# Overlap changes at the start of the expert loop: split first weight refill, later overflow slot table, delayed loads and Pool work

A Trainium2 kernel in raw Bass, reviewed for correctness before it was run.

## The reference

~~~python
import math
import jax, jax.numpy as jnp
from jax import lax
import numpy as np
D_MODEL = 1024
BATCH = 1
SEQ = 512
DEPTH = 1
D_ATTN = 512
HEAD_DIM = 64
N_ATTN_HEADS = D_ATTN // HEAD_DIM
D_CONV = D_MODEL - D_ATTN
N_CONV_GROUPS = D_CONV // 64
CONV_WIDTH = 3
Q_BLOCK = 128
D_IN_PROJ = 3 * D_ATTN + 3 * D_CONV
N_GROUPS = 4
EXPERTS_PER_GROUP = 8
N_EXPERTS = N_GROUPS * EXPERTS_PER_GROUP
TOP_K_IN_GROUP = 2
D_EXPERT = 256
DEEPNORM_ALPHA = (2.0 * DEPTH) ** 0.25
DEEPNORM_BETA = (8.0 * DEPTH) ** -0.25
N_ADA = 6
LN_EPS = 1e-5
kernel_name = "hybrid_stickbreak_shortconv_hmoe_deepnorm_adaln"
def _layer_norm(x, g, b):
    xf = x.astype(jnp.float32)
    mu = jnp.mean(xf, axis=-1, keepdims=True)
    var = jnp.mean(jnp.square(xf - mu), axis=-1, keepdims=True)
    y = (xf - mu) * lax.rsqrt(var + LN_EPS)
    return (y * g.astype(jnp.float32) + b.astype(jnp.float32)).astype(x.dtype)
def _stick_breaking_attention(q, k, v):
    seq = q.shape[2]
    scale = HEAD_DIM ** -0.5
    outs = []
    for blk in range(seq // Q_BLOCK):
        start = blk * Q_BLOCK
        end = start + Q_BLOCK
        qb = q[:, :, start:end].astype(jnp.float32)
        kb = k[:, :, :end].astype(jnp.float32)
        vb = v[:, :, :end]
        z = jnp.einsum('bhqd,bhkd->bhqk', qb, kb) * scale
        t_pos = start + jnp.arange(Q_BLOCK)
        s_pos = jnp.arange(end)
        causal = s_pos[None, :] < t_pos[:, None]
        log_stay = jnp.where(causal, jax.nn.log_sigmoid(-z), 0.0)
        log_stay_after = lax.cumsum(log_stay, axis=3, reverse=True) - log_stay
        a = jnp.where(causal, jnp.exp(jax.nn.log_sigmoid(z) + log_stay_after), 0.0)
        outs.append(jnp.einsum('bhqk,bhkd->bhqd', a.astype(vb.dtype), vb))
    return jnp.concatenate(outs, axis=2)
def _causal_depthwise_conv(u, w):
    seq = u.shape[1]
    up = jnp.pad(u, ((0, 0), (CONV_WIDTH - 1, 0), (0, 0)))
    return sum(w[kk][None, None, :] * up[:, kk:kk + seq] for kk in range(CONV_WIDTH))
def _hierarchical_moe(h, w_rg, b_rg, w_re, b_re, w_gate, w_up, w_down):
    t = h.shape[0]
    hf = h.astype(jnp.float32)
    group_logits = hf @ w_rg.astype(jnp.float32) + b_rg.astype(jnp.float32)
    group_probs = jax.nn.softmax(group_logits, axis=-1)
    g_prob, g_idx = lax.top_k(group_probs, 1)
    exp_logits = (hf @ w_re.astype(jnp.float32) + b_re.astype(jnp.float32))
    exp_logits = exp_logits.reshape(t, N_GROUPS, EXPERTS_PER_GROUP)
    sel_logits = jnp.take_along_axis(exp_logits, g_idx[:, :, None], axis=1)[:, 0]
    sel_probs = jax.nn.softmax(sel_logits, axis=-1)
    top_p, top_i = lax.top_k(sel_probs, TOP_K_IN_GROUP)
    top_w = top_p / jnp.sum(top_p, axis=-1, keepdims=True) * g_prob
    in_group = jnp.sum(jax.nn.one_hot(top_i, EXPERTS_PER_GROUP, dtype=jnp.float32)
                       * top_w[:, :, None], axis=1)
    combine = jax.nn.one_hot(g_idx[:, 0], N_GROUPS, dtype=jnp.float32)[:, :, None] \
        * in_group[:, None, :]
    combine = combine.astype(h.dtype)
    w_gate = w_gate.reshape(N_GROUPS, EXPERTS_PER_GROUP, D_MODEL, D_EXPERT)
    w_up = w_up.reshape(N_GROUPS, EXPERTS_PER_GROUP, D_MODEL, D_EXPERT)
    w_down = w_down.reshape(N_GROUPS, EXPERTS_PER_GROUP, D_EXPERT, D_MODEL)
    y = jnp.zeros_like(h)
    for g in range(N_GROUPS):
        hid = jax.nn.silu(jnp.einsum('td,edf->tef', h, w_gate[g])) \
            * jnp.einsum('td,edf->tef', h, w_up[g])
        y = y + jnp.einsum('tef,te,efd->td', hid, combine[:, g], w_down[g])
    return y
def setup_inputs(seed: int = 0) -> dict:
    key = jax.random.key(seed)
    ks = jax.random.split(key, 20)
    f32 = jnp.float32
    d = D_MODEL
    x = jax.random.normal(ks[0], (BATCH, SEQ, d), f32)
    c = jax.random.normal(ks[1], (BATCH, d), f32)
    w_ada = jax.random.normal(ks[2], (DEPTH, d, N_ADA * d), f32) * (0.1 * d ** -0.5)
    ada_noise = 0.01 * jax.random.normal(ks[3], (DEPTH, N_ADA, d), f32)
    gate_bias = jnp.array([0.0, 0.0, 1.0, 0.0, 0.0, 1.0], f32)[None, :, None]
    b_ada = (ada_noise + gate_bias).reshape(DEPTH, N_ADA * d)
    w_in = jax.random.normal(ks[4], (DEPTH, d, D_IN_PROJ), f32) * d ** -0.5
    conv_w = jax.random.normal(ks[5], (DEPTH, CONV_WIDTH, D_CONV), f32) * CONV_WIDTH ** -0.5
    w_out = jax.random.normal(ks[6], (DEPTH, d, d), f32) * (d ** -0.5 * DEEPNORM_BETA)
    ln1_g = 1.0 + 0.01 * jax.random.normal(ks[7], (DEPTH, d), f32)
    ln1_b = 0.01 * jax.random.normal(ks[8], (DEPTH, d), f32)
    w_router_group = jax.random.normal(ks[9], (DEPTH, d, N_GROUPS), f32) * d ** -0.5
    b_router_group = 0.01 * jax.random.normal(ks[10], (DEPTH, N_GROUPS), f32)
    w_router_expert = jax.random.normal(ks[11], (DEPTH, d, N_EXPERTS), f32) * d ** -0.5
    b_router_expert = 0.01 * jax.random.normal(ks[12], (DEPTH, N_EXPERTS), f32)
    w_gate = jax.random.normal(ks[13], (DEPTH, N_EXPERTS, d, D_EXPERT), f32) * d ** -0.5
    w_up = jax.random.normal(ks[14], (DEPTH, N_EXPERTS, d, D_EXPERT), f32) * d ** -0.5
    w_down = jax.random.normal(ks[15], (DEPTH, N_EXPERTS, D_EXPERT, d), f32) \
        * (D_EXPERT ** -0.5 * DEEPNORM_BETA)
    ln2_g = 1.0 + 0.01 * jax.random.normal(ks[16], (DEPTH, d), f32)
    ln2_b = 0.01 * jax.random.normal(ks[17], (DEPTH, d), f32)
    return {"x": x, "c": c, "w_ada": w_ada, "b_ada": b_ada, "w_in": w_in,
            "conv_w": conv_w, "w_out": w_out, "ln1_g": ln1_g, "ln1_b": ln1_b,
            "w_router_group": w_router_group, "b_router_group": b_router_group,
            "w_router_expert": w_router_expert, "b_router_expert": b_router_expert,
            "w_gate": w_gate, "w_up": w_up, "w_down": w_down,
            "ln2_g": ln2_g, "ln2_b": ln2_b}
def reference(x, c, w_ada, b_ada, w_in, conv_w, w_out, ln1_g, ln1_b,
              w_router_group, b_router_group, w_router_expert, b_router_expert,
              w_gate, w_up, w_down, ln2_g, ln2_b):
    bsz, seq, d = x.shape
    for l in range(DEPTH):
        ada = (jax.nn.silu(c) @ w_ada[l] + b_ada[l]).reshape(bsz, N_ADA, d)
        shift1, scale1, gate1, shift2, scale2, gate2 = [ada[:, i][:, None, :] for i in range(N_ADA)]
        h = x * (1.0 + scale1) + shift1
        proj = h @ w_in[l]
        q, k, v, cb, cc, cx = jnp.split(
            proj, np.cumsum([D_ATTN, D_ATTN, D_ATTN, D_CONV, D_CONV]).tolist(), axis=-1)
        to_heads = lambda t: t.reshape(bsz, seq, N_ATTN_HEADS, HEAD_DIM).transpose(0, 2, 1, 3)
        attn = _stick_breaking_attention(to_heads(q), to_heads(k), to_heads(v))
        attn = attn.transpose(0, 2, 1, 3).reshape(bsz, seq, D_ATTN)
        conv = cb * _causal_depthwise_conv(cc * cx, conv_w[l])
        mix = jnp.concatenate([attn, conv], axis=-1) @ w_out[l]
        x = _layer_norm(DEEPNORM_ALPHA * x + gate1 * mix, ln1_g[l], ln1_b[l])
        h2 = (x * (1.0 + scale2) + shift2).reshape(bsz * seq, d)
        moe = _hierarchical_moe(h2, w_router_group[l], b_router_group[l],
                                w_router_expert[l], b_router_expert[l],
                                w_gate[l], w_up[l], w_down[l]).reshape(bsz, seq, d)
        x = _layer_norm(DEEPNORM_ALPHA * x + gate2 * moe, ln2_g[l], ln2_b[l])
    return x
_drawn_inputs = setup_inputs
def setup_inputs(seed=0):
    import zlib
    import numpy as np
    out = dict(_drawn_inputs(seed))
    spreads = {}
    factors = {'ln1_g': 4.21,
     'ln1_b': 4.394,
     'b_router_group': 8.0,
     'b_router_expert': 7.73,
     'ln2_g': 5.714,
     'ln2_b': 5.744}
    for name, (base, spread) in spreads.items():
        noise = np.random.default_rng([zlib.crc32(name.encode()), seed]).standard_normal(out[name].shape)
        drawn = base * np.exp(spread * noise) if base else spread * noise
        out[name] = __import__('jax').numpy.asarray(drawn.astype(out[name].dtype))
    for name, factor in factors.items():
        out[name] = (out[name] * factor).astype(out[name].dtype)
    return out
~~~

## The kernel before

This version passed the check below.

Parts that the change does not touch are left out, as marked.

~~~python
from contextlib import ExitStack
import concourse.bass as bass
from concourse import mybir
F32 = mybir.dt.float32
BF16 = mybir.dt.bfloat16
I32 = mybir.dt.int32
U32 = mybir.dt.uint32
ALU = mybir.AluOpType
ACT = mybir.ActivationFunctionType
AX = mybir.AxisListType.X
P = 128
D = 1024
T = 512
KC = D // P
TC = T // P
DA = 512
HD = 64
NH = DA // HD
NF = DA // P
CONV_W = 3
NG, EPG = 4, 8
NE = NG * EPG
FE = 256
NADA = 6
EPS = 1e-5
ALPHA = 2.0 ** 0.25
BIG = 1e30
GPAD = 8
NR = GPAD + NE
SLOTS = 64
HALF = NE // 2
NPAIR = NE // 2
NOVB = 16
NOVP = NOVB // 2
NCOL = NPAIR + NOVP
RING = 3
LAST0 = (NPAIR + RING - 1) // RING
SKIP = 4096
CW = 256
W_BUFS, ADA_BUFS = 2, 3
NADACH = NADA * D // CW
ADA1 = 2 * D // CW
COLS = [(0, 2), (2, 2), (4, 2), (6, 2)]
GRP = 6
Q, K_, V_, CB, CC, CX = (n * DA // CW for n in range(6))
W_ORDER = [K_ + 1, V_, V_ + 1, CC, CX, CB, CC + 1, CX + 1, CB + 1]
TURNS = "WW" + 9 * "A" + "W" + 3 * "A" + "W" + 3 * "A" + 2 * "W" + "A" + 3 * "W"
# ... lines 48 to 50 left out
SEQ = stage_order()
assert len(SEQ) == len(W_ORDER) + NADACH - ADA1
CONV_OUT = [(kind, f) for g in range(2) for kind in ("cc", "cx", "cb") for f in (2 * g, 2 * g + 1)]
NOWHERE = 1024
OVT = 256
QROW = {3: 0, 2: 512, 0: 896, 1: 1024}
KROW = {0: 0, 1: 512, 3: 896, 2: 1024}
ZW = 1280
NPH = NH // 2
def layer_kernel(nc, x, c, w_ada, b_ada, w_in, conv_w, w_out, ln1_g, ln1_b, w_router_group,
# ... lines 61 to 63 left out
    with ctx:
# ... lines 65 to 67 left out
        def sem(name):
            return ctx.enter_context(nc.semaphore(name))
        KB = 1024
        EXP_B = 24 * KB
# ... lines 72 to 148 left out
        def rtm(name, shape, dt=F32):
# ... lines 150 to 152 left out
            o = rt[0]
            rt[0] += n * (2 if dt == BF16 else 4)
            assert rt[0] <= REST + 28 * KB
            return at(name, shape, o, dt)
# ... lines 157 to 160 left out
        not_g = rtm("not_g", [P, TC, NG])
        t32 = rtm("t32", [P, TC, NE])
        oh = rtm("oh", [P, 2, TC, NE])
        rowhot = rtm("rowhot", [P, 8, P], BF16)
        oh_t = at("oh_t", [P, 2, TC, NE], rt[0] - 2 * 8 * P)
        colhot = rtm("colhot", [P, 8, 3, NPAIR], BF16)
        colhot_ov = rtm("colhot_ov", [P, 8, 3, NOVP], BF16)
        mb = rtm("mb", [P, TC, NE], BF16)
        cum = [rtm(f"cum{n}", [P, 16 + NE]) for n in range(2)]
        g4 = rtm("g4", [P, 2, TC, NG])
        sc = rtm("sc", [P, 20, 2, TC])
        ps = ctx.enter_context(nc.psum_tensor("ps", [P, 8, 512], F32))
        flat = ps.rearrange("p b n -> p (b n)")
        h2_dram = nc.dram_tensor("h2_dram", [T, D], F32, kind="Internal").ap()
        y_dram = nc.dram_tensor("y_dram", [2 * T, D], F32, kind="Internal").ap()
        ld_c, ld_b24, ld_cw, ld_br1, ld_g1, ld_b1, ld_wr, ld_br, ld_wo, ld_g2 = (
            sem(n) for n in ("ld_c", "ld_b24", "ld_cw", "ld_br1", "ld_g1", "ld_b1", "ld_wr", "ld_br", "ld_wo", "ld_g2"))
        ld_w = [sem(f"ld_w{n}") for n in range(W_BUFS)]
        ld_ada_rest = [sem(f"ld_ada_rest{n}") for n in range(ADA_BUFS)]
        ld_ada = [[sem(f"ld_ada{c}{h}") for h in range(2)] for c in range(len(COLS))]
        ld_x, ld_first = ([sem(f"{n}{c}") for c in range(len(COLS))] for n in ("ld_x", "ld_first"))
        ld_gu = [[sem(f"ld_gu{u}{e}") for e in range(2)] for u in range(RING)]
        ld_dn = [[sem(f"ld_dn{u}{e}") for e in range(2)] for u in range(RING)]
        ld_y = [[sem(f"ld_y{i}{k}") for k in range(2)] for i in range(TC)]
        st_h2 = [sem(f"st_h2{n}") for n in range(2)]
        gathered = [sem(f"gathered{u}") for u in range(RING)]
        ov_gathered, xg_clear = sem("ov_gathered"), sem("xg_clear")
        scattered = [sem(f"scattered{u}") for u in range(RING)]
        ov_ld = sem("ov_ld")
        st_out = sem("st_out")
        fills, consts = sem("fills"), sem("consts")
        exp_c, cs_ready = sem("exp_c"), sem("cs_ready")
        ada_done, cols_done = sem("ada_done"), sem("cols_done")
        cw_done, cw_ev = sem("cw_done"), sem("cw_ev")
        xt_done, xt_ev, ht_done = sem("xt_done"), sem("xt_ev"), sem("ht_done")
        proj_done, proj_ev = sem("proj_done"), sem("proj_ev")
        conv_done, conv_ev = sem("conv_done"), sem("conv_ev")
        z_done, stay_done, take_done = sem("z_done"), sem("stay_done"), sem("take_done")
        stay_masked, take_masked, scan_done = sem("stay_masked"), sem("take_masked"), sem("scan_done")
        prob_done, probt_done, probt_ev = sem("prob_done"), sem("probt_done"), sem("probt_ev")
        av_done, av_ev = sem("av_done"), sem("av_ev")
        row_done, row_ev, rows_ready, scaled = sem("row_done"), sem("row_ev"), sem("rows_ready"), sem("scaled")
        out_done, mixg_done, var_done, rstd_done = sem("out_done"), sem("mixg_done"), sem("var_done"), sem("rstd_done")
        h2_done, h2t_done, h2t_ev, logit_done = sem("h2_done"), sem("h2t_done"), sem("h2t_ev"), sem("logit_done")
        gsub_done, gexp_done, esub_done, eexp_done = sem("gsub_done"), sem("gexp_done"), sem("esub_done"), sem("eexp_done")
        mb_done, pos_done, hot_done, tab_done, slots_ready = (
            sem("mb_done"), sem("pos_done"), sem("hot_done"), sem("tab_done"), sem("slots_ready"))
        flag_ready = sem("flag_ready")
        pads = sem("pads")
        shift_done, normed = sem("shift_done"), sem("normed")
        x1_done, pool_did, dve_did = sem("x1_done"), sem("pool_did"), sem("dve_did")
        xe_done, xe_ev, gu_done, silu_done, hid_done = (
            sem("xe_done"), sem("xe_ev"), sem("gu_done"), sem("silu_done"), sem("hid_done"))
        tr_done, tr_ev, dn_done, y_ev = sem("tr_done"), sem("tr_ev"), sem("dn_done"), sem("y_ev")
        xe_half, xe_half_ev = sem("xe_half"), sem("xe_half_ev")
        diag_done, summed = sem("diag_done"), sem("summed")
        centred, divided, fin_done = sem("centred"), sem("divided"), [sem(f"fin_done{i}") for i in range(TC)]
        def wait(eng, s, n):
            if not isinstance(n, int) or n > 0:
                eng.wait_ge(s, n)
        def w_cols(i):
            return slice(i * CW, (i + 1) * CW)
        def acc_of(i):
            return acc_rows[:, w_cols(i - ADA1)]
        def conv_before(kind, f):
            return CONV_OUT.index((kind, f)) + 1
        ROW_BANK = (0, 1, 2, 3, 0, 1, 6, 7)
        PROJ_USED = [8, 12, 16]
# ... lines 229 to 255 left out
        def _(sp):
# ... lines 257 to 260 left out
            def load_cols(c):
                k, m = COLS[c]
                rows = w_ada[0].rearrange("(p k) n -> p k n", k=KC)
                for half in range(2):
                    ks = slice(half * KC // 2, (half + 1) * KC // 2)
                    for s in range(2):
                        sp.dma_start(ada_in[c][:, ks, s], rows[:, ks, s * D + k * P:s * D + (k + m) * P]
                                     ).then_inc(ld_ada[c][half], 16)
            def load_first(c):
                k, m = COLS[c]
# ... lines 271 to 284 left out
            for what in SEQ:
                kind, i = what
                buf, ld, before_it = stage_of(what)
                if before_it > 0:
                    released(sp, ("w", W_ORDER[w_at[what] - W_BUFS]) if kind == "w" else ("ada", i - ADA_BUFS))
                elif kind == "w":
                    sp.wait_ge(ada_done, 1)
                elif i - ADA1 < 2:
                    sp.wait_ge(ada_done, 2)
                src = w_ada[0].rearrange("(p k) n -> p k n", k=KC) if kind == "ada" else \
                    w_in[0].rearrange("(k p) n -> p k n", p=P)
                sp.dma_start(buf[:], src[:, :, w_cols(i)]).then_inc(ld, 16)
            sp.wait_ge(ada_done, len(COLS) + NADACH - ADA1 - 1)
            sp.dma_start(w_r[:, :, 0:NG], w_router_group[0].rearrange("(p k) g -> p k g", k=KC)).then_inc(ld_wr, 16)
# ... lines 299 to 301 left out
            sp.dma_start(wo[:], w_out[0].rearrange("(k p) n -> p k n", p=P)).then_inc(ld_wo, 16)
            def load_gu(u, e, ex):
                for g, w in enumerate((w_gate, w_up)):
                    src = w[0, bass.ds(ex, 1)].rearrange("o (p k) f -> p (o k) f", k=KC)
                    sp.dma_start(w_gu[u][e][:, g], src).then_inc(ld_gu[u][e], 16)
            def load_dn(u, e, ex):
                src = w_down[0, bass.ds(ex, 1)].rearrange("o (a p) n -> p (o a) n", p=P)
                sp.dma_start(w_dn[u][e][:], src).then_inc(ld_dn[u][e], 16)
            sp.wait_ge(row_done, 6)
            sp.wait_ge(ada_done, len(COLS) + NADACH - ADA1)
            for j in range(RING):
                if j == 1:
                    sp.wait_ge(av_done, NH // 2)
                    sp.wait_ge(conv_ev, len(CONV_OUT))
                if j == 2:
                    sp.wait_ge(out_done, 2 * TC)
                for e in range(2):
                    if (j, e) == (2, 1):
                        sp.wait_ge(logit_done, TC)
                    load_gu(j, e, j + e * HALF)
                    if (j, e) == (2, 1):
                        for n in range(2):
                            sp.wait_ge(st_h2[n], 32)
                    if (j, e) != (0, 1):
                        load_dn(j, e, j + e * HALF)
            sp.wait_ge(row_done, 8)
            load_dn(0, 1, HALF)
            def refill(i, u, first=False):
                j3 = RING * i - RING + u
                sp.wait_ge(gu_done, 2 * j3 + 1)
                load_gu(u, 0, RING * i + u)
                if not first:
                    sp.wait_ge(dn_done, 2 * j3)
                    load_dn((u - 1) % RING, 1, RING * i + u - 1 + HALF)
                sp.wait_ge(gu_done, 2 * j3 + 2)
                load_gu(u, 1, RING * i + u + HALF)
                sp.wait_ge(dn_done, 2 * j3 + 1)
                load_dn(u, 0, RING * i + u)
            for u in range(RING):
                refill(1, u, first=u == 0)
            with sp.Fori(2, NPAIR // RING) as i:
                for u in range(RING):
                    refill(i, u)
            refill(NPAIR // RING, 0)
            sp.wait_ge(dn_done, NE - 2 * RING)
            load_dn(0, 1, NPAIR - 1 + HALF)
            sp.wait_ge(flag_ready, 1)
            more = sp.value_load(flag[0:1, 0:1], min_val=0, max_val=NOVB)
            with sp.If(more > 0):
                with sp.Fori(0, NOVP) as j:
                    sp.wait_ge(dn_done, NE + 2 * j)
                    for e in range(2):
                        ex = sp.value_load(blk_exp[0:1, bass.ds(j + e * NOVP, 1)], min_val=0, max_val=NE - 1)
                        for g, w in enumerate((w_gate, w_up)):
                            sp.dma_start(w_gu[0][e][:, g], w[0, bass.ds(ex, 1)].rearrange("o (p k) f -> p (o k) f", k=KC)
                                         ).then_inc(ov_ld, 16)
                        sp.dma_start(w_dn[0][e][:], w_down[0, bass.ds(ex, 1)].rearrange("o (a p) n -> p (o a) n", p=P)
                                     ).then_inc(ov_ld, 16)
                sp.wait_ge(scattered[0], 16 * (LAST0 + NOVP))
            sp.wait_ge(dn_done, NE - 3)
            sp.dma_start(g2r[:], ln2_g[0].partition_broadcast(P)).then_inc(ld_g2, 16)
# ... lines 363 to 381 left out
        def _(pool):
# ... lines 383 to 392 left out
            g.iota(highv[:], [[0, 2], [2 * P, TC]], base=0, channel_multiplier=0, allow_small_or_imprecise_dtypes=True)
            pool.wait_ge(fills, 5)
            g.affine_select(out=ident[:], in_=ident[:], compare_op=ALU.not_equal, fill=1.0, base=0,
                            pattern=[[-1, P]], channel_multiplier=1).then_inc(consts, 1)
            g.affine_select(out=before[:], in_=ones_b[:], compare_op=ALU.is_gt, fill=0.0, base=0,
                            pattern=[[1, P]], channel_multiplier=-1)
            g.memset(block_end[:], 0.0).then_inc(consts, 1)
            pool.wait_ge(consts, 2)
            for i in range(TC):
                end = QROW[i] + (i + 1) * P
                g.memset(block_end[:, end - 1:end], 1.0).then_inc(consts, 1)
            pool.wait_ge(ada_done, len(COLS))
            for n in range(2):
                g.memset(stay[n][:, ZW:ZW + 1], 1.0).then_inc(consts, 1)
# ... lines 407 to 413 left out
            for h in range(NH):
                pool.wait_ge(stay_done, h + 1)
                mask(stay[h % 2], 1.0, stay_masked)
                pool.wait_ge(take_done, h + 1)
                mask(prob[h % 2], 0.0, take_masked)
            pool.wait_ge(rows_ready, 1)
            g.tensor_scalar(g1r[:], g1r[:], ALPHA, None, ALU.mult).then_inc(scaled, 1)
            g.tensor_scalar(b1r[:], b1r[:], ALPHA, None, ALU.mult).then_inc(scaled, 1)
            def inv_std(n):
                pool.wait_ge(var_done, n + 1)
                g.tensor_tensor(rstd[:, n:n + 1], var_e[:, n:n + 1], mh[:], ALU.pow).then_inc(rstd_done, 1)
            def x1_rows(i):
                pool.wait_ge(scaled, 2)
                pool.wait_ge(normed, i + 1)
                g.tensor_tensor(xs[:, i], xs[:, i], g1r[:], ALU.mult).then_inc(pool_did, 1)
                pool.wait_ge(pool_did, i + 1)
                g.tensor_tensor(xs[:, i], xs[:, i], b1r[:], ALU.add).then_inc(x1_done, 1)
            def gather(j, buf, sem_done):
                g.indirect_dma_start(out=buf[:], out_offset=None, in_=h2_dram,
                                     in_offset=bass.IndirectOffsetOnAxis(ap=slot_tok[:, j:j + 1], axis=0),
                                     bounds_check=T - 1, oob_is_err=False).then_inc(sem_done, 16)
            def scatter(j, buf, sem_done):
                g.indirect_dma_start(out=y_dram, out_offset=bass.IndirectOffsetOnAxis(ap=slot_row[:, j:j + 1], axis=0),
                                     in_=buf[:], in_offset=None,
                                     bounds_check=2 * T - 1, oob_is_err=False).then_inc(sem_done, 16)
            def inv_std_shift(n):
                inv_std(n)
                pool.wait_ge(rstd_done, n + 1)
                g.tensor_tensor(shift_n[:, n:n + 1], neg_mean[:, n:n + 1], rstd[:, n:n + 1], ALU.mult).then_inc(shift_done, 1)
            for i in range(TC):
                inv_std_shift(i)
                if i < TC - 1:
                    x1_rows(i)
            pool.wait_ge(out_done, 2 * TC)
            g.memset(xg[0][:], 0.0).then_inc(xg_clear, 1)
            pool.wait_ge(mixg_done, 2 * TC)
            g.memset(xg[1][:], 0.0).then_inc(xg_clear, 1)
            pool.wait_ge(slots_ready, 1)
            for n in range(2):
                pool.wait_ge(st_h2[n], 32)
            for j in range(RING):
                if j == 2:
                    x1_rows(TC - 1)
                    pool.wait_ge(x1_done, TC)
                    g.memset(xg[2][:], 0.0).then_inc(xg_clear, 1)
                pool.wait_ge(xg_clear, j + 1)
                gather(j, xg[j], gathered[j])
            for j in range(NPAIR):
                u = j % RING
                if j + RING < NPAIR:
                    pool.wait_ge(xe_done, j + 1)
                    gather(j + RING, xg[u], gathered[u])
                pool.wait_ge(y_ev, 2 * j + 2)
                scatter(j, ysb[u], scattered[u])
            pool.wait_ge(flag_ready, 1)
            more = pool.value_load(flag[0:1, 0:1], min_val=0, max_val=NOVB)
            with pool.If(more > 0):
                pool.wait_ge(xe_done, NPAIR)
                for j in range(NOVP):
                    pool.wait_ge(xe_done, NPAIR + j)
                    gather(NPAIR + j, xg[0], ov_gathered)
                    pool.wait_ge(y_ev, NE + 2 * j + 2)
                    scatter(NPAIR + j, ysb[0], scattered[0])
            inv_std(TC)
            inv_std_shift(TC + 1)
            pool.wait_ge(divided, 1)
            g.tensor_tensor(xs[:, 1], xs[:, 1], g2r[:], ALU.mult).then_inc(pool_did, 1)
            inv_std(TC + 2)
            inv_std(TC + 3)
            pool.wait_ge(pool_did, TC + 1)
            g.tensor_tensor(xs[:, 1], xs[:, 1], bb2r[:], ALU.add).then_inc(fin_done[1], 1)
        @block.scalar
        def _(act):
# ... lines 487 to 498 left out
            for n in range(16):
                act.wait_ge(proj_done, n + 1)
                src = ps[:, n % 8]
                if n < 4:
                    s.mul(qT[:, n], src, HD ** -0.5).then_inc(proj_ev, 1)
                elif n < 8:
                    s.copy(kT[:, n - 4], src).then_inc(proj_ev, 1)
                else:
                    half, i = divmod(n - 8, TC)
                    s.copy(v[:, i, w_cols(half)], src[:, 0:CW]).then_inc(proj_ev, 1)
            def sigmoids(h):
                act.wait_ge(z_done, h // 2 + 1)
# ... lines 511 to 545 left out
            def row_out(r):
                act.wait_ge(row_done, r + 1)
                dst = (gate1r, b2r, a2r, gate2r)[r // 2]
                s.copy(dst[:, (r % 2) * 512:(r % 2 + 1) * 512], ps[:, ROW_BANK[r]]).then_inc(row_ev, 1)
            act.wait_ge(conv_done, len(CONV_OUT))
            for r in range(6):
# ... lines 552 to 568 left out
            for half in range(2):
                ks = slice(half * KC // 2, (half + 1) * KC // 2)
                act.wait_ge(h2t_done, TC + half)
                act.wait_ge(logit_done, TC - 1)
                s.copy(h2T[:, ks].rearrange("p k t -> p (k t)"), flat[:, half * 512:(half + 1) * 512]).then_inc(h2t_ev, 1)
            normal(TC - 1)
            act.wait_ge(gsub_done, 1)
# ... lines 576 to 580 left out
            def xe_copy(j, u):
                act.wait_ge(xe_done, j + 1)
                if not isinstance(j, int) or j >= RING:
                    act.wait_ge(gu_done, 2 * j - 2 * RING + 2)
                s.copy(xT[u].rearrange("p k t -> p (k t)"), flat[:, 0:D]).then_inc(xe_ev, 1)
            def hid_t(y, e):
                act.wait_ge(tr_done, y + 1)
# ... lines 588 to 590 left out
            def silu(y, e):
                act.wait_ge(gu_done, y + 1)
                if not isinstance(y, int) or y >= 2:
                    act.wait_ge(hid_done, y - 1)
# ... lines 595 to 606 left out
            act.wait_ge(xe_done, 1)
            s.copy(xT[0][:, KC // 2:].rearrange("p k t -> p (k t)"), flat[:, 512:D]).then_inc(xe_ev, 1)
            for u in range(RING):
                pair(0, u, first=u == 0)
# ... lines 611 to 617 left out
            with act.If(more > 0):
                with act.Fori(0, NOVP) as j:
                    act.wait_ge(xe_done, NPAIR + j + 1)
                    s.copy(xT[0].rearrange("p k t -> p (k t)"), flat[:, 0:D]).then_inc(xe_ev, 1)
                    for e in range(2):
                        act.wait_ge(gu_done, NE + 2 * j + e + 1)
                        s.activation(silu_sb[e][:], ps[:, 2 + e, 0:P], ACT.Silu).then_inc(silu_done, 1)
                        act.wait_ge(tr_done, NE + 2 * j + e + 1)
# ... lines 626 to 632 left out
        def _(dve):
# ... lines 634 to 680 left out
            w.tensor_copy(b_cols[:, 0], shift_b).then_inc(cw_ev, 1)
            w.tensor_scalar(b_cols[:, 1], scale_b, 1.0, None, ALU.add).then_inc(cw_ev, 1)
            dve.wait_ge(cw_ev, 3)
            for c in range(len(COLS)):
# ... lines 685 to 718 left out
            for p in range(NPH):
# ... lines 720 to 724 left out
                for i in ada_in_pair[p]:
                    ada(i)
            dve.wait_ge(row_ev, 6)
            dve.wait_ge(ld_g1, 16)
            dve.wait_ge(ld_b1, 16)
# ... lines 730 to 735 left out
            def moments(n):
                settle()
                link(w.bn_aggr(mv[:, n], bn[:]))
                if n < TC + 2:
                    did(w.tensor_scalar(neg_mean[:, n:n + 1], mv[:, n, 0:1], -1.0, None, ALU.mult))
                w.tensor_scalar(var_e[:, n:n + 1], mv[:, n, 1:2], EPS, None, ALU.add).then_inc(var_done, 1)
            for i in range(TC):
                wait(dve, h2_done, i)
# ... lines 744 to 804 left out
            MO = T // SLOTS - 1
# ... lines 806 to 833 left out
            link(w.scalar_tensor_tensor(out=rowv, in0=beyond, scalar=float(NOWHERE), in1=rowv, op0=ALU.mult, op1=ALU.add))
            row_hot(rowv).then_inc(hot_done, 1)
            w.tensor_tensor(g4[:, 0], lg[:, :, 0:NG], g_top[:, :, 0:1].to_broadcast([P, TC, NG]), ALU.subtract
                            ).then_inc(gsub_done, 1)
# ... lines 838 to 865 left out
            pick(blk0, first_blk.unsqueeze(1).unsqueeze(1).to_broadcast([P, 2, TC, NE]))
            link(w.tensor_scalar(tmp, pos, 1.0 / SLOTS, None, ALU.mult))
            blocks_beyond(kc8(over), kc8(tmp), 8, ALU.is_ge)
            link(w.scalar_tensor_tensor(out=colo, in0=blk0, scalar=-1.0, in1=over, op0=ALU.add, op1=ALU.add))
            link(w.tensor_scalar(q2, colo, float(NOVP), None, ALU.is_ge))
            link(w.scalar_tensor_tensor(out=colo, in0=q2, scalar=-float(NOVP), in1=colo, op0=ALU.mult, op1=ALU.add))
            link(w.tensor_tensor(tmp, q2, over, ALU.subtract))
            link(w.scalar_tensor_tensor(out=rowv, in0=tmp, scalar=float(SLOTS), in1=pos, op0=ALU.mult, op1=ALU.add))
            link(w.tensor_scalar(tmp, beyond, -1.0, -float(NOWHERE), ALU.add, ALU.mult))
            link(w.tensor_tensor(rowv, rowv, tmp, ALU.add))
            for half in range(2):
                b3 = oh_t[:].rearrange("p k c e -> p (k c) e")
                link(w.tensor_tensor(b3, incl.unsqueeze(1).to_broadcast([P, 8, NE]),
                                     iota[:, 8 * half:8 * half + 8].unsqueeze(2).to_broadcast([P, 8, NE]), ALU.is_le))
                link(w.tensor_reduce(sc[:, 15 + half].rearrange("p k c -> p (k c)"), b3, AX, ALU.add))
            link(w.tensor_scalar(blk_exp[:], sc[:, 15:17].rearrange("p n k c -> p (n k c)"), float(NE - 1), None, ALU.min))
            column_hot(colhot_ov, colo, NOVP)
            settle()
            row_hot(rowv).then_inc(hot_done, 1)
            def overflow_slots():
                dve.wait_ge(tab_done, 2)
                link(slots_of(ps[:, 5, OVT:OVT + 3 * NOVP].rearrange("p (s n) -> p s n", s=3), NPAIR, NOVP))
                w.tensor_copy(flag[:], incl[:, NE - 1:NE]).then_inc(flag_ready, 1)
                dve.wait_ge(flag_ready, 1)
            def hidden(y, e):
                dve.wait_ge(silu_done, y + 1)
                if not isinstance(y, int) or y >= 2:
                    dve.wait_ge(tr_done, y - 1)
                w.tensor_tensor(hid[e][:], ps[:, 2 + e, P:2 * P], silu_sb[e][:], ALU.mult).then_inc(hid_done, 1)
            def y_out(y, e, u, i=0):
                dve.wait_ge(dn_done, y + 1)
                if e == 0 and (not isinstance(i, int) or i > 0):
                    dve.wait_ge(scattered[u], 16 * i)
                for b in range(2):
                    ins = w.tensor_tensor(ysb[u][e * HD:(e + 1) * HD, b * 512:(b + 1) * 512],
                                          ps[b * HD:(b + 1) * HD, 6 + e, :],
                                          gate2r[b * HD:(b + 1) * HD, b * 512:(b + 1) * 512], ALU.mult)
                ins.then_inc(y_ev, 1)
            def pair(i, u, first=False):
                j = RING * i + u
                hidden(2 * j, 0)
                if first:
                    overflow_slots()
                else:
                    y_out(2 * j - 1, 1, (u - 1) % RING)
                hidden(2 * j + 1, 1)
                y_out(2 * j, 0, u, i)
            dve.wait_ge(row_ev, 8)
            for u in range(RING):
                pair(0, u, first=u == 0)
            with dve.Fori(1, NPAIR // RING) as i:
                for u in range(RING):
                    pair(i, u)
            dve.wait_ge(xe_done, NPAIR - 2)
            for i in range(1, TC):
                for k in range(2):
                    w.tensor_scalar(diag[:, i - 1, k], ident[:], wk[:, k, i:i + 1], None, ALU.mult).then_inc(diag_done, 1)
            pair(NPAIR // RING, 0)
            y_out(NE - 1, 1, 0)
            more = dve.value_load(flag[0:1, 0:1], min_val=0, max_val=NOVB)
            with dve.If(more > 0):
                with dve.Fori(0, NOVP) as j:
                    dve.wait_ge(scattered[0], 16 * LAST0 + 16 * j)
                    for e in range(2):
                        dve.wait_ge(silu_done, NE + 2 * j + e + 1)
                        w.tensor_tensor(hid[e][:], ps[:, 2 + e, P:2 * P], silu_sb[e][:], ALU.mult).then_inc(hid_done, 1)
                        dve.wait_ge(dn_done, NE + 2 * j + e + 1)
# ... lines 933 to 936 left out
                        ins.then_inc(y_ev, 1)
            def statistics(i, src):
                for n in range(2):
                    did(w.bn_stats(bn[:, n], src[:, n * 512:(n + 1) * 512]))
                moments(TC + i)
            def centre(i, src):
                settle()
                w.scalar_tensor_tensor(out=xs[:, i], in0=src, scalar=mv[:, TC + i, 0:1], in1=g2r[:],
                                       op0=ALU.subtract, op1=ALU.mult).then_inc(centred, 1)
            def finish(i, cols):
# ... lines 947 to 973 left out
        def _(pe):
# ... lines 975 to 1110 left out
            def transpose_h2(i, halves=1):
                pe.wait_ge(row_ev, 6)
                if i > 0:
                    pe.wait_ge(h2t_ev, i)
                for half in range(halves):
                    pe.wait_ge(h2_done, i + 1 + half)
                    for k in range(half * KC // halves, (half + 1) * KC // halves):
                        ins = t.transpose(flat[:, k * P:(k + 1) * P], by_channel(h2p[i % 2])[:, k], ident[:])
                    ins.then_inc(h2t_done, 1)
            def route(i, halves=1):
                for half in range(halves):
                    pe.wait_ge(h2t_ev, i + 1 + half)
                    for k in range(half * KC // halves, (half + 1) * KC // halves):
                        ins = t.matmul(ps[:, 2 + i // 3, i % 3 * NR:(i % 3 + 1) * NR], h2T[:, k], w_r[:, k],
# ... lines 1125 to 1132 left out
            for r in (4, 5):
                pe.wait_ge(row_ev, r - 3)
                spread_row(r)
            project_out(1)
# ... lines 1137 to 1149 left out
            t.matmul(ps[:, 5, 0:P], before[:], m2d, start=True, stop=False, skip_group_check=True)
            for c in range(1, TC):
                t.matmul(ps[:, 5, c * NE:P], ones_b[:], m2d[:, 0:(TC - c) * NE], start=False, stop=False, skip_group_check=True)
            for c in range(TC):
                ins = t.matmul(ps[:, 5, P:P + NE], ones_b[:], mb[:, c], start=False, stop=c == TC - 1, skip_group_check=True)
            ins.then_inc(pos_done, 1)
            def slot_table(n, to, cols):
                pe.wait_ge(hot_done, n)
                for c in range(8):
                    ins = t.matmul(to, rowhot[:, c], cols[:, c].rearrange("p s n -> p (s n)"), start=c == 0, stop=c == 7)
                ins.then_inc(tab_done, 1)
            slot_table(1, ps[:, 4, 0:3 * NPAIR], colhot)
            pe.wait_ge(ada_done, len(COLS) + NADACH - ADA1)
            for r in (6, 7):
                spread_row(r)
            def expert_rows(u, sem_done, sem_half=None):
                for k in range(KC):
                    if sem_half is not None and k == KC // 2:
                        ins.then_inc(sem_half, 1)
                    ins = t.transpose(flat[:, k * P:(k + 1) * P], by_channel(xg[u])[:, k], ident[:])
                ins.then_inc(sem_done, 1)
            def gate_up(e, u, slot, sem_done, second_half=None):
                for k in range(KC):
                    if second_half is not None and k == KC // 2:
                        pe.wait_ge(second_half, 1)
                    for a in range(2):
                        ins = t.matmul(ps[a * SLOTS:(a + 1) * SLOTS, 2 + e, 0:2 * P],
                                       xT[u][:, k, e * SLOTS:(e + 1) * SLOTS],
                                       w_gu[slot][e][:, :, k, a * P:(a + 1) * P], start=k == 0, stop=k == KC - 1)
                ins.then_inc(sem_done, 1)
            def down(e, slot, sem_done):
                for a in range(2):
                    for b in range(2):
                        ins = t.matmul(ps[b * SLOTS:(b + 1) * SLOTS, 6 + e, :], hidT[e][:, a * SLOTS:(a + 1) * SLOTS],
                                       w_dn[slot][e][:, a, b * 512:(b + 1) * 512], start=a == 0, stop=a == 1)
                ins.then_inc(sem_done, 1)
            def turn(y, e):
                pe.wait_ge(hid_done, y + 1)
                if not isinstance(y, int) or y >= 2:
                    pe.wait_ge(tr_ev, y - 1)
                t.transpose(ps[:, 4 + e, 0:P], hid[e][:], ident[:]).then_inc(tr_done, 1)
            def finish(y, e, u, i):
                pe.wait_ge(tr_ev, y + 1)
                pe.wait_ge(ld_dn[u][e], 16 * (i + 1))
                if not isinstance(y, int) or y >= 2:
                    pe.wait_ge(y_ev, y - 1)
                down(e, u, dn_done)
            def pair(i, u, first=False, last=False):
                j = RING * i + u
                pu, pi = ((u - 1) % RING, i - 1 if u == 0 else i)
                if not first:
                    turn(2 * j - 1, 1)
                if first:
                    pe.wait_ge(xe_half_ev, 1)
                else:
                    pe.wait_ge(xe_ev, j + 1)
                pe.wait_ge(ld_gu[u][0], 32 * (i + 1))
                if not first:
                    pe.wait_ge(hid_done, 2 * j - 1)
                gate_up(0, u, u, gu_done, xe_ev if first else None)
                if first:
                    slot_table(2, ps[:, 5, OVT:OVT + 3 * NOVP], colhot_ov)
                    pe.wait_ge(row_ev, 8)
                else:
                    finish(2 * j - 1, 1, pu, pi)
                turn(2 * j, 0)
                pe.wait_ge(ld_gu[u][1], 32 * (i + 1))
                if not first:
                    pe.wait_ge(hid_done, 2 * j)
                gate_up(1, u, u, gu_done)
                if not last:
                    nu = (u + 1) % RING
                    pe.wait_ge(gathered[nu], 16 * ((i + 1 if nu == 0 else i) + 1))
                    pe.wait_ge(xe_ev, j + 1)
                    expert_rows(nu, xe_done)
                finish(2 * j, 0, u, i)
            pe.wait_ge(gathered[0], 16)
            expert_rows(0, xe_done, xe_half)
            for u in range(RING):
                pair(0, u, first=u == 0)
            with pe.Fori(1, NPAIR // RING) as i:
                for u in range(RING):
                    pair(i, u)
            pair(NPAIR // RING, 0, last=True)
            turn(NE - 1, 1)
            finish(NE - 1, 1, 0, NPAIR // RING)
            pe.wait_ge(flag_ready, 1)
            more = pe.value_load(flag[0:1, 0:1], min_val=0, max_val=NOVB)
            with pe.If(more > 0):
                with pe.Fori(0, NOVP) as j:
                    pe.wait_ge(ov_gathered, 16 * (j + 1))
                    pe.wait_ge(y_ev, NE + 2 * j)
                    expert_rows(0, xe_done)
                    pe.wait_ge(xe_ev, NPAIR + j + 1)
                    pe.wait_ge(ov_ld, 96 * (j + 1))
                    for e in range(2):
                        gate_up(e, 0, 0, gu_done)
                        pe.wait_ge(hid_done, NE + 2 * j + e + 1)
                        t.transpose(ps[:, 4 + e, 0:P], hid[e][:], ident[:]).then_inc(tr_done, 1)
                        pe.wait_ge(tr_ev, NE + 2 * j + e + 1)
                        down(e, 0, dn_done)
            pe.wait_ge(x1_done, TC)
# ... lines 1252 to 1263 left out
_INS = ["x", "c", "w_ada", "b_ada", "w_in", "conv_w", "w_out", "ln1_g", "ln1_b", "w_router_group",
        "b_router_group", "w_router_expert", "b_router_expert", "w_gate", "w_up", "w_down", "ln2_g", "ln2_b"]
_OUTS = [((1, T, D), "float32")]
def kernel(**inputs):
# ... lines 1268 to 1273 left out
    for name in _INS:
        a = _np.ascontiguousarray(inputs[name])
        arrays[f"in_{name}_dram"] = a
        args.append(nc.dram_tensor(f"in_{name}_dram", a.shape, _mybir.dt.from_np(a.dtype), kind="ExternalInput").ap())
    for i, (shape, dtype) in enumerate(_OUTS):
        dt = _mybir.dt.from_np(_np.dtype(dtype))
        args.append(nc.dram_tensor(f"out_{i}_dram", shape, dt, kind="ExternalOutput").ap())
# ... lines 1281 to 1284 left out
~~~

## The change

The change shortens the path into the first expert pairs. The first refill of gate/up slot 0 is split, so that half of the next expert's weights can be fetched once PE has used the first four contraction chunks. The overflow slot table leaves the critical path: PE builds it after the second pair's transposes, and VectorE evaluates it after the second `hidden`. The down-weight load for slot 0 also waits for the first gather, and the last `x1_rows` on Pool waits until VectorE has finished the routing one-hots.

~~~diff
--- before.py
+++ after.py
@@ -178,8 +178,9 @@
         ld_w = [sem(f"ld_w{n}") for n in range(W_BUFS)]
         ld_ada_rest = [sem(f"ld_ada_rest{n}") for n in range(ADA_BUFS)]
         ld_ada = [[sem(f"ld_ada{c}{h}") for h in range(2)] for c in range(len(COLS))]
         ld_x, ld_first = ([sem(f"{n}{c}") for c in range(len(COLS))] for n in ("ld_x", "ld_first"))
+        half_done, ld_half = sem("half_done"), sem("ld_half")
         ld_gu = [[sem(f"ld_gu{u}{e}") for e in range(2)] for u in range(RING)]
         ld_dn = [[sem(f"ld_dn{u}{e}") for e in range(2)] for u in range(RING)]
         ld_y = [[sem(f"ld_y{i}{k}") for k in range(2)] for i in range(TC)]
         st_h2 = [sem(f"st_h2{n}") for n in range(2)]
@@ -324,13 +325,22 @@
                             sp.wait_ge(st_h2[n], 32)
                     if (j, e) != (0, 1):
                         load_dn(j, e, j + e * HALF)
             sp.wait_ge(row_done, 8)
+            sp.wait_ge(gathered[0], 16)
             load_dn(0, 1, HALF)
             def refill(i, u, first=False):
                 j3 = RING * i - RING + u
-                sp.wait_ge(gu_done, 2 * j3 + 1)
-                load_gu(u, 0, RING * i + u)
+                if first:
+                    for half, (used, landed_sem) in enumerate(((half_done, ld_half), (gu_done, ld_gu[u][0]))):
+                        ks = slice(half * KC // 2, (half + 1) * KC // 2)
+                        sp.wait_ge(used, 1)
+                        for g, w in enumerate((w_gate, w_up)):
+                            src = w[0, RING].rearrange("(p k) f -> p k f", k=KC)
+                            sp.dma_start(w_gu[u][0][:, g, ks], src[:, ks]).then_inc(landed_sem, 16)
+                else:
+                    sp.wait_ge(gu_done, 2 * j3 + 1)
+                    load_gu(u, 0, RING * i + u)
                 if not first:
                     sp.wait_ge(dn_done, 2 * j3)
                     load_dn((u - 1) % RING, 1, RING * i + u - 1 + HALF)
                 sp.wait_ge(gu_done, 2 * j3 + 2)
@@ -452,8 +462,9 @@
             for n in range(2):
                 pool.wait_ge(st_h2[n], 32)
             for j in range(RING):
                 if j == 2:
+                    pool.wait_ge(hot_done, 2)
                     x1_rows(TC - 1)
                     pool.wait_ge(x1_done, TC)
                     g.memset(xg[2][:], 0.0).then_inc(xg_clear, 1)
                 pool.wait_ge(xg_clear, j + 1)
@@ -903,13 +914,13 @@
                 ins.then_inc(y_ev, 1)
             def pair(i, u, first=False):
                 j = RING * i + u
                 hidden(2 * j, 0)
+                if not first:
+                    y_out(2 * j - 1, 1, (u - 1) % RING)
+                hidden(2 * j + 1, 1)
                 if first:
                     overflow_slots()
-                else:
-                    y_out(2 * j - 1, 1, (u - 1) % RING)
-                hidden(2 * j + 1, 1)
                 y_out(2 * j, 0, u, i)
             dve.wait_ge(row_ev, 8)
             for u in range(RING):
                 pair(0, u, first=u == 0)
@@ -1167,11 +1178,12 @@
                     if sem_half is not None and k == KC // 2:
                         ins.then_inc(sem_half, 1)
                     ins = t.transpose(flat[:, k * P:(k + 1) * P], by_channel(xg[u])[:, k], ident[:])
                 ins.then_inc(sem_done, 1)
-            def gate_up(e, u, slot, sem_done, second_half=None):
+            def gate_up(e, u, slot, sem_done, second_half=None, sem_half=None):
                 for k in range(KC):
                     if second_half is not None and k == KC // 2:
+                        ins.then_inc(sem_half, 1)
                         pe.wait_ge(second_half, 1)
                     for a in range(2):
                         ins = t.matmul(ps[a * SLOTS:(a + 1) * SLOTS, 2 + e, 0:2 * P],
                                        xT[u][:, k, e * SLOTS:(e + 1) * SLOTS],
@@ -1205,13 +1217,10 @@
                     pe.wait_ge(xe_ev, j + 1)
                 pe.wait_ge(ld_gu[u][0], 32 * (i + 1))
                 if not first:
                     pe.wait_ge(hid_done, 2 * j - 1)
-                gate_up(0, u, u, gu_done, xe_ev if first else None)
-                if first:
-                    slot_table(2, ps[:, 5, OVT:OVT + 3 * NOVP], colhot_ov)
-                    pe.wait_ge(row_ev, 8)
-                else:
+                gate_up(0, u, u, gu_done, *((xe_ev, half_done) if first else ()))
+                if not first:
                     finish(2 * j - 1, 1, pu, pi)
                 turn(2 * j, 0)
                 pe.wait_ge(ld_gu[u][1], 32 * (i + 1))
                 if not first:
@@ -1221,13 +1230,17 @@
                     nu = (u + 1) % RING
                     pe.wait_ge(gathered[nu], 16 * ((i + 1 if nu == 0 else i) + 1))
                     pe.wait_ge(xe_ev, j + 1)
                     expert_rows(nu, xe_done)
+                if first:
+                    slot_table(2, ps[:, 5, OVT:OVT + 3 * NOVP], colhot_ov)
+                    pe.wait_ge(row_ev, 8)
                 finish(2 * j, 0, u, i)
             pe.wait_ge(gathered[0], 16)
             expert_rows(0, xe_done, xe_half)
             for u in range(RING):
                 pair(0, u, first=u == 0)
+            pe.wait_ge(ld_half, 32)
             with pe.Fori(1, NPAIR // RING) as i:
                 for u in range(RING):
                     pair(i, u)
             pair(NPAIR // RING, 0, last=True)
~~~

## The check

The check is the build for the chip, then a run in the instruction-level simulator with its race detector on. The run must end, and the outputs must be finite and agree with the reference within bounds. The ways it can end:

A. it passes
B. a data race: two accesses to the same memory (SBUF, PSUM or DRAM) that nothing orders, a PSUM bank conflict among them
C. a semaphore race: a wait that different increments can meet, or an increment or clear that is not ordered with a wait and can change what the wait sees
D. deadlock or hang: instructions wait on each other for ever, whether the build finds the cycle, the simulator stops, or the run times out
E. NaN or inf turns up in an output or on the way
F. wrong values: finite, but they differ from the reference by more than the check allows
G. a read of memory that was never written or still holds another tile's data, or an access out of bounds
H. the build refuses the kernel: no space, an operand or instruction that the hardware rules do not allow, or a check of the builder such as low-precision accumulation
I. the chip stops the program with an error

## The review, before the run

**Bank 5 of PSUM (highest risk).** It has two users around the first pair. `slot_table(2, ps[:, 5, OVT:OVT + 3 * NOVP], colhot_ov)` puts the overflow table in columns 256 to 279, and VectorE reads it in `overflow_slots`. `t.transpose(ps[:, 4 + e, 0:P], ...)` with e = 1 writes columns 0 to 127 of the same bank, on all partitions.

Before the change, VectorE ran `hidden(0,0)`, `overflow_slots`, `hidden(1,1)`. PE's `turn(1, 1)` waits `hid_done >= 2`, which `hidden(1,1)` supplies, so the table read was finished before the transpose wrote bank 5.

Now the order is `hidden(0,0)`, `hidden(1,1)`, `overflow_slots`, so `hid_done` reaches 2 before the table is read. PE's sequence is:
- `expert_rows(1)` and `slot_table(2)`, which raises `tab_done` to 2;
- `row_ev >= 8`;
- `finish(0, ...)`, which waits `tr_ev >= 1` from ScalarE and `ld_dn[0][0] >= 16`, then runs `down`;
- `turn(1, 1)`, which waits only `hid_done >= 2`, since y = 1 skips the `tr_ev` wait.

None of these follows the VectorE read. `flag_ready` does, but PE waits on it only after the whole expert loop. `y_ev` is first waited on in `finish` with y >= 2.

PE's write and VectorE's read of bank 5 are therefore unordered. ScalarE's later `hid_t` read of bank 5 is also unordered with the VectorE read. The columns are disjoint. The Trainium skill's PSUM page states that collisions go by bank and quadrant, whatever the address. Four 512-column matmuls in `down` probably separate the two in time, but time is not an ordering.

**Lifetime of `rowhot` and `colhot_ov`.** `slot_table(2)` now follows `turn(0,0)` and `expert_rows(1)`. ScalarE may write `hidT[0]` and `xT[1]` before the table matmuls have read their operands. Whether those buffers share bytes is in the omitted layout. This is a smaller suspicion of the same kind.

**Split refill.** `half_done` is incremented on the matmul k = 3, a = 1, so chunks 0 to 3 of both g have been read. The first DMA pair writes exactly `[:, g, 0:4]`, while PE goes on to read chunks 4 to 7. These are interleaved but disjoint. Concurrent interleaved writes already exist in `load_cols`. The second pair waits `gu_done >= 1`. Safe.

**Counts.** `ld_half` gets 2 × 16 = 32, and PE waits 32 before the loop. `ld_gu[0][0]` gets 32 at first and 32 from the second half, which makes the 64 that `pair(1, 0)` wants. Later refills of slot 0 follow `gu_done >= 7`, after PE has waited on `ld_half`. Source expert `w[0, RING]` is expert 3, as before, with the same `(p k)` layout.

**SP's new wait on `gathered[0] >= 16`.** The gather needs `slots_ready`, `st_h2` and `xg_clear`, none of which needs `load_dn(0, 1)`. The next increment of `gathered[0]` follows `xe_done >= 1`, hence after the first gather. There is no cycle and no ambiguity.

**Pool's `hot_done >= 2`.** VectorE raises it before its pair loop. Gathers 0 and 1 are issued before the wait, so `expert_rows(1)` is not held by it. No visible VectorE step before it needs the last `x1_rows`.

**Deadlock from the reorder.** `hidden(1,1)` needs `gate_up(1)`, which needs no overflow table. `slot_table(2)` needs `hot_done` 2, which is already due. `overflow_slots` then gets `tab_done` 2. It drains.

**Banks 6 and 7.** `row_ev >= 8` still precedes the first `down`. Bank 4 remains protected, because `hid_done` 1 comes after VectorE's read of the first table.

**Build and numerics.** `ins` exists at k = 4. The visible list of semaphores comes to about 140, below the 256 on the core, of which some are reserved. The arithmetic is unchanged.

Least trusted: `overflow_slots()` after `hidden(2 * j + 1, 1)`, against `turn(1, 1)` in bank 5.

A 0.19, B 0.70, C 0.03, D 0.03, E 0.01, F 0.02, G 0.01, H 0.01, I 0.00

Forecast: B.

## The result

The version failed with a data race.

~~~text
PsumBankConflict: PSUM bank conflict (core 0): DVE READ(ps) and the earlier PE WRITE(ps) both use PSUM bank 5, partitions 0-31, and nothing orders them: the earlier instruction is PE instruction #632 and engine DVE is only synchronized with PE instructions through #627. Two engines may not access one 2048-byte PSUM bank within the same 32-partition quadrant at the same time, reads included and whether or not their bytes overlap (here partitions 0-127 on PE and 0-127 on DVE): the bank is one single-ported RAM per partition and the hardware does not arbitrate. On trn2 the NEFF runs to completion and NRT reports TRAINIUM_NC_ERROR_TYPE_PSUM_COLLISION (NRT_EXEC_COMPLETED_WITH_ERR, code 1004), a colliding read can return corrupted data and a colliding Activation or DVE write is mostly dropped; measured for every pairing of a PE write, an Activation read or write and a DVE read or write in one block, clean across quadrants and across banks. Order the two with a semaphore wait, or put them on different banks. (neuron-cc's scheduler fences such pairs, in a pass concourse does not run; Tile serializes the accesses to each PSUM bank.)
Prior Instruction I-3044 :  PE Matmult wait:S[hid_done]>=2 out=[dt.float32@ps_set+2560:[[4096, 128], [1, 128]]] in=[dt.float32@ident_122_set:[[128, 128], [1, 128]], dt.float32@hid1_130_set:[[128, 128], [1, 128]]] start_tensor_calc=True stop_tensor_calc=True is_transpose=True tile_size=(128, 128) tile_position=(0, 0)  update:S[tr_done]++1
Current Instruction I-2038 : DVE TensorScalarPtr wait:S[tab_done]>=2 out=[dt.float32@lem_154_set:[[128, 128], [1, 8]]] in=[dt.float32@ps_set+2832:[[4096, 128], [1, 8]], -1, -4096] op0=AluOpType.add reverse0=False op1=AluOpType.mult reverse1=False apply_transpose=False is_tensor_scalar_addr=False is_scalar_tensor_tensor=False is_tensor_tensor_scan=False negate_second_output=False  update:S[dve_did]++1
~~~

## The repair

A later version passed the same check. Against the failing version:

~~~diff
--- before.py
+++ after.py
@@ -1229,18 +1229,20 @@
                 if not last:
                     nu = (u + 1) % RING
                     pe.wait_ge(gathered[nu], 16 * ((i + 1 if nu == 0 else i) + 1))
                     pe.wait_ge(xe_ev, j + 1)
                     expert_rows(nu, xe_done)
                 if first:
                     slot_table(2, ps[:, 5, OVT:OVT + 3 * NOVP], colhot_ov)
                     pe.wait_ge(row_ev, 8)
                 finish(2 * j, 0, u, i)
+                if first:
+                    pe.wait_ge(flag_ready, 1)
             pe.wait_ge(gathered[0], 16)
             expert_rows(0, xe_done, xe_half)
             for u in range(RING):
                 pair(0, u, first=u == 0)
             pe.wait_ge(ld_half, 32)
             with pe.Fori(1, NPAIR // RING) as i:
                 for u in range(RING):
                     pair(i, u)
             pair(NPAIR // RING, 0, last=True)
~~~

## Why

The fault is the swap in VectorE's `pair`. `hidden(2 * j + 1, 1)` now stands before `if first: overflow_slots()`, and this removed the only ordering between two users of PSUM bank 5.

The first user is the overflow table. PE writes it with `slot_table(2, ps[:, 5, OVT:OVT + 3 * NOVP], colhot_ov)`, and VectorE reads it in `overflow_slots`. The second user is `t.transpose(ps[:, 4 + e, 0:P], hid[e][:], ident[:])` with e = 1.

The message matches these lines.
- The PE output starts at `ps_set+2560`, and 2560 = 5 × 512, so it covers bank 5, columns 0 to 127. The wait `hid_done>=2` with input `hid1` fits `turn(1, 1)`, called at j = 1 as `turn(2 * j - 1, 1)`.
- The VectorE input starts at `ps_set+2832`, and 2832 − 2560 = 272 = OVT + 2 × NOVP. That is the third block of eight columns of the overflow table, and the wait `tab_done>=2` agrees.
- VectorE is synchronized with PE through #627, and the conflict is with #632. If #627 is the matmul that raises `tab_done` to 2, the four matmuls of `down` are #628 to #631 and the transpose is #632. The count fits if the waits take no numbers of their own.

Before the change VectorE ran `hidden(0,0)`, `overflow_slots`, `hidden(1,1)`. The second increment of `hid_done` therefore came after the table had been read, and `turn(1, 1)` waits for exactly that increment. Nothing said that this wait also protected bank 5.

After the change `hid_done` reaches 2 before VectorE starts on the table. On PE, between `slot_table(2)` and `turn(1, 1)`, stand the waits on `row_ev`, `tr_ev` and `ld_dn[0][0]` and then `hid_done >= 2`. None of them follows the table read. The wait on `tr_ev` in `turn` is skipped for y = 1, and the wait on `y_ev` in `finish` is skipped for y = 0. PE's wait on `flag_ready` came only after the expert loop.

The columns are disjoint, 0 to 127 against 256 to 279. The rule goes by bank and quadrant, so that does not help.

The repair adds `if first: pe.wait_ge(flag_ready, 1)` after `finish(2 * j, 0, u, i)`. `flag_ready` is raised by the `tensor_copy` that follows `link(slots_of(...))`, so PE passes only when the table has been read, and `turn(1, 1)` is the next PE write to bank 5. This is a true ordering, not a silencing of the check. It also covers ScalarE's read in `hid_t(1, 1)`, which waits on `tr_done` and so follows the transpose.

The wait closes no cycle. `slot_table(2)` and the second `gate_up`, which VectorE needs, stand earlier in PE's code.

The rest stayed unchanged in the passing version: the split refill with `half_done` and `ld_half`, SP's wait on `gathered[0]`, Pool's wait on `hot_done`, and the later place of `slot_table(2)`. The split refill and the two waits have nothing to do with the fault. The later `slot_table(2)` is not the cause by itself: with VectorE's old order, `hid_done` would still follow the table read (not run). Putting `overflow_slots()` back before the second `hidden` should therefore cure it too (not run).

The evidence does not settle whether the two accesses overlapped in simulated time. The report states only that nothing orders them, and that the PE write came earlier.

## On a chip

It could do harm on a chip. The Trainium skill's PSUM page states that TensorE writing and VectorE reading one bank in the same quadrant at once raises `PSUM_COLLISION` (status 1004) and mostly gives the reader wrong data, even at disjoint columns. Nothing shown says that the two would meet in time; wrong overflow slots would reach the output only when the `more > 0` branches run, while the error status would not depend on that, and neither would a wrong ScalarE read of the same bank in `hid_t(1, 1)`, which the failing version also leaves unordered with VectorE's read.

## The review in hindsight

The review forecast B and named the pair that the tool reported. The deciding step was to ask what had ordered the two bank 5 users before the swap: "`turn(1, 1)` waits `hid_done >= 2`, which `hidden(1,1)` supplies, so the table read was finished before the transpose wrote bank 5." It then went through PE's remaining waits with y = 1 put in, found that none follows the table read, and judged by bank rather than by column.

One remark was weaker. "Four 512-column matmuls in `down` probably separate the two in time" supposes that VectorE reads first, yet the report names the PE transpose as the earlier instruction. The review did not rest on it.

The side suspicion about `rowhot` and `colhot_ov` was not borne out. The repaired version keeps `slot_table(2)` in its later place and passed.

## What to carry to other kernels

When work is moved past a semaphore increment, list everything that the increment used to order, including PSUM reads that its name does not mention. Here `hid_done` had been guarding a table read in the same bank as the next transpose.
Check PSUM sharing by bank and 32-partition quadrant, not by columns, and put the first trips' numbers into the conditional waits: those that skip y < 2 give no protection at the start of the pipeline.
